# A change to a kernel

A Trainium2 kernel in raw Bass. Each change is traced through the code before it is run; then its result is given, and at the end why.

## The inputs

From the reference program:

~~~python
D_MODEL = 1024
BATCH = 1
SEQ = 1024
DEPTH = 2
DEC_BATCH = 1
DEC_SEQ = 64
PAST_LEN = 1024
CHUNK = 64
D_MIX = D_MODEL
A_WIDTH = D_MIX // 2
A_BLOCKS = 8
A_BLOCK_W = A_WIDTH // A_BLOCKS
CONV_W = 4
LRU_C = 8.0
B_HEAD_DIM = 64
B_WIDTH = D_MIX // 4
B_HEADS = B_WIDTH // B_HEAD_DIM
IDX_HEADS = 8
IDX_DIM = 32
TOPK_MAX = 256
C_HALF = 32
C_HEAD_DIM = 2 * C_HALF
C_WIDTH = D_MIX // 4
C_HEADS = C_WIDTH // C_HEAD_DIM
Q_BLOCK = 128
EPS = 1e-6
IN_SIZES = (A_WIDTH, A_WIDTH, B_WIDTH, B_WIDTH, B_WIDTH, B_WIDTH, IDX_HEADS * IDX_DIM, IDX_DIM, IDX_HEADS,
            C_WIDTH, C_WIDTH, C_WIDTH, C_WIDTH)
D_IN = sum(IN_SIZES)
kernel_name = 'hybrid_rglru_dsa_diffattn_stream_step'
~~~

The reference program's inputs, by name, type and shape:

~~~text
x_prompt: float32 [1, 1024, 1024]
x_sample: float32 [1, 64, 1024]
cache_a_conv: float32 [2, 1, 3, 512]
state_a_h: float32 [2, 1, 512]
cache_b_k: float32 [2, 1, 1024, 4, 64]
cache_b_v: float32 [2, 1, 1024, 4, 64]
cache_b_kidx: float32 [2, 1, 1024, 32]
cache_c_k: float32 [2, 1, 1024, 4, 64]
cache_c_v: float32 [2, 1, 1024, 4, 64]
norm_pre: float32 [2, 1024]
norm_post: float32 [2, 1024]
w_in: float32 [2, 1024, 3368]
w_out: float32 [2, 1024, 1024]
a_conv_w: float32 [2, 4, 512]
a_conv_b: float32 [2, 512]
a_rg_w: float32 [2, 8, 64, 64]
a_rg_b: float32 [2, 512]
a_in_w: float32 [2, 8, 64, 64]
a_in_b: float32 [2, 512]
a_lambda: float32 [2, 512]
c_lam_q1: float32 [2, 32]
c_lam_k1: float32 [2, 32]
c_lam_q2: float32 [2, 32]
c_lam_k2: float32 [2, 32]
c_subln: float32 [2, 64]
~~~

## The kernel

This version passes the check below. Parts that the changes do not touch are left out, as marked.

~~~python
import concourse.bass as bass
from concourse import mybir
from contextlib import ExitStack
DEPTH = 2
P = 128
DM = 1024
KT = DM // P
NPR, NSA = 1024, 64
N = NPR + NSA
NT = 9
SAMPLE = NT - 1
PAST = 1024
AW = 512
AJ = AW // P
TAPS = 4
AXW = (TAPS - 1) + NPR + (TAPS - 1) + NSA
ACW = AXW - (TAPS - 1)
AS0 = NPR + TAPS - 1
HB, DB = 4, 64
HC, DC = 4, 64
CHALF = 32
HI, DI = 8, 32
TOPK = 256
EPS = 1e-6
LRU_C = 8.0
BW = 256
UW = 256
BANK = 512
LOWEST = -3.4028234663852886e38
MASKED = -1e30
UNITS = ["iq", "ik", "ax0", "ax1", "ag0", "ag1", "ck", "cq", "bk", "bq", "bv", "bg", "cv", "cg"]
RING = 2
C_CONVW, C_CONVB, C_RB, C_IB, C_LAM, C_BUF, C_H0 = 0, 16, 20, 24, 28, 32, 44
C_GPRE, C_INIT, C_LAMV, C_SUB = 48, 56, 58, 58 + 4 * CHALF
C_N = C_SUB + DC
def rows(t):
    return P if t < SAMPLE else NSA
def width(t):
    return P * (t + 1) if t < SAMPLE else PAST + NSA
def pieces(w):
    return [(c, min(BANK, w - c)) for c in range(0, w, BANK)]
def even_pieces(w):
    n = -(-w // BANK)
    return [(w // n * i, BANK * i, w // n) for i in range(n)]
TOKENS = [(0, 384), (384, 384), (768, 320)]
FBANKS = 4
GATE = [(0, 364), (364, 364), (728, 363)]
TMG = [(0, 2), (2, 4), (4, 6), (6, 8), (8, 9)]
SCORED = [t for t in range(NT) if width(t) > TOPK]
SC0, _at = {}, 0
for _t in SCORED:
    SC0[_t] = _at
    _at += width(_t)
SCW = _at
IXW = SCW // 2 + N
ORDER = [2, SAMPLE, 3, 0, 1, 4, 5, 6, 7]
BITS = 31
SPLITS = [8, 8, BITS - 16]
FIRST_PROJ = 3
BACKLOG = 4
YTR = 2
def schedule():
    units = [(t, kind, h) for t in ORDER for kind in "CB" for h in range(4)]
    steps = []
    per = 8
    waiting = []
    finish = []
    def qk(i):
        return [("qk", i, m) for m in range(2 if units[i][1] == "C" else 1)]
    def some_proj():
        if not waiting:
            return []
        n, q = waiting.pop(0)
        return [("proj", n, q)] + ([("square", n)] if q == 3 else [])
    steps += qk(0)
    for i, (t, kind, h) in enumerate(units):
        nk = -(-width(t) // P)
        groups = [("tr", i, g) for g in range(-(-nk // 4))]
        nxt = qk(i + 1) if i + 1 < len(units) else []
        fill = []
        if i >= per * (ORDER.index(SAMPLE) + 1) + FIRST_PROJ and (kind == "C" or len(waiting) > BACKLOG):
            fill = some_proj()
        steps += nxt[:1]
        pv = [("pv", i - 1)] if i else []
        if len(groups) == 1:
            steps += pv
        if finish:
            steps.append(("rows", finish.pop(0)))
        steps += nxt[1:] + fill + groups[:1]
        if fill and fill[-1][0] == "square":
            finish.append(fill[-1][1])
        if len(groups) > 1:
            steps += pv
        steps += groups[1:]
        if i % per == YTR and i >= per:
            steps.append(("ytr", i // per - 1))
            waiting += [(i // per - 1, q) for q in range(4)]
    steps.append(("pv", len(units) - 1))
    steps += [("rows", n) for n in finish]
    while waiting:
        f = some_proj()
        steps += f + ([("rows", f[-1][1])] if len(f) > 1 else [])
    steps.append(("ytr", NT - 1))
    waiting += [(NT - 1, q) for q in range(4)]
    while waiting:
        f = some_proj()
        steps += f + ([("rows", f[-1][1])] if len(f) > 1 else [])
    return units, steps
def front():
    def mm(u, s, p):
        return [("mm", u, s, p, k) for k in range(KT)]
    steps = [("xt", 0), ("xt", 1), ("xt", 2)] + mm("iq", 0, 0) + [("xt", 3)] + mm("iq", 1, 0)
    steps += [("xt", 4), ("xt", 5)] + mm("iq", 0, 1) + [("xt", 6), ("xt", 7), ("xt", 8)] + mm("iq", 1, 1)
    steps += mm("iq", 0, 2) + mm("iq", 1, 2)
    for p in range(3):
        steps += mm("ik", 0, p)
    todo = [k for u in UNITS[2:6] for s in range(2) for p in range(3) for k in mm(u, s, p)]
    steps += todo[:KT]
    todo = todo[KT:]
    steps += [("iw",), ("iqs", SCORED[0], 0), ("iqs", SCORED[0], 1)]
    credit = 0.0
    for t in SCORED:
        w = min(width(t), PAST)
        for h in range(HI):
            steps.append(("ix", t, h))
            credit += 0.25 + w / 960 - w / 2400
            if h in (3, 5) and t != SCORED[-1]:
                steps.append(("iqs", SCORED[SCORED.index(t) + 1], h // 4))
            while credit > 0.64 and todo:
                steps.append(todo.pop(0))
                credit -= 0.64
    steps.append(("ixr",))
    steps += todo
    steps += [("ga", j, g, p) for j in range(AJ) for g in range(2) for p in range(3)]
    steps += [k for u in UNITS[6:10] for s in range(2) for p in range(3) for k in mm(u, s, p)]
    return steps + [("tm", u, g) for u in UNITS[10:] for g in range(len(TMG))]
ATT, STEPS = schedule()
FRONT = front()
MAPS = [s for s in STEPS if s[0] == "qk"]
SLOT = {k: n for n, k in enumerate(MAPS)}
RINGJOB = {k: n for n, k in enumerate([("fm",) + s[1:4] if s[0] == "mm" else s for s in FRONT
                                       if s[0] in ("ga", "tm") or (s[0] == "mm" and s[4] == 0)])}
XJOB = {k: n for n, k in enumerate([s for s in FRONT if s[0] in ("xt", "iw", "iqs", "ix", "ixr")])}
UNIT_END = {u: ("fm", u, 1, 2) for u in UNITS[:10]} | {u: ("tm", u, len(TMG) - 1) for u in UNITS[10:]}
UNIT_END["ik"] = ("fm", "ik", 0, 2)
TJOB = {k: n for n, k in enumerate([s for s in STEPS if s[0] in ("tr", "ytr")])}
def groups_of(i):
    return -(-(-(-width(ATT[i][0]) // P)) // 4)
def build(nc, x0, w_in, acst, gate_w, npost, w_out, ckT, kidxT, vcache,
          y, o_k, o_ik, o_v, o_conv, o_h):
    f32, bf16, i32, u16 = mybir.dt.float32, mybir.dt.bfloat16, mybir.dt.int32, mybir.dt.uint16
    ALU = mybir.AluOpType
    ACT = mybir.ActivationFunctionType
    X = mybir.AxisListType.X
    ctx = ExitStack()
    with ctx:
        f32r = mybir.dt.float32r
        room = [nc.sbuf_base]
        def region(name, cols):
            at = (room[0] + 31) // 32 * 32
            room[0] = at + 4 * cols
            return nc.alloc_sbuf_tensor_at(name, [P, cols], f32, offset=at), at
        def rounded(name, cols, at):
            return nc.alloc_sbuf_tensor_at(name, [P, cols], f32r, offset=at)
        def sb(name, cols, dt=f32):
            at = (room[0] + 31) // 32 * 32
            room[0] = at + cols * (2 if dt == bf16 else 4)
            return nc.alloc_sbuf_tensor_at(name, [P, cols], dt, offset=at)
# ... lines 169 to 187 left out
        sm = sb("sm", 256)
        smi = sb("smi", 32, i32)
# ... lines 190 to 202 left out
        tall = r_vg[:, AJ * ACW:2 * AJ * ACW]
        ax = [r_ax[:, j * AXW:(j + 1) * AXW] for j in range(AJ)]
# ... lines 205 to 218 left out
        unsel = {t: ixh[:, SC0[t]:SC0[t] + width(t)] for t in SCORED}
        eqs = ixh[:, SCW:SCW + N]
        eqn = r_ix[:, :].bitcast(u16)[:, SCW + N:SCW + 2 * N]
        sc = {t: r_sc[:, SC0[t]:SC0[t] + width(t)] for t in SCORED}
# ... lines 223 to 234 left out
        cnt, need = sm[:, 104:111], sm[:, 112:119]
        bitf = sm[:, 120:121]
# ... lines 237 to 245 left out
        sso, rso = sm[:, 176:178], sm[:, 178:180]
        hl = sm[:, 184:192].rearrange("p (j g) -> p j g", j=AJ)
        cvl = sm[:, 192:216].rearrange("p (j g c) -> p j g c", j=AJ, g=2)
        lamp = sm[:, 216:217]
        v, smask, cb, kb = smi[:, 0:7], smi[:, 7:14], smi[:, 14:21], smi[:, 21:28]
        bitv = smi[:, 28:29]
        lamjunk = sb("lamjunk", CHALF)
        sub2 = sb("sub2", DC)
        ps = ctx.enter_context(nc.psum_tensor("ps", [P, 8 * BANK], f32))
        slot_ap = [ps[:, 0:3 * BANK], ps[:, 3 * BANK:6 * BANK]]
        tbank = ps[:, 6 * BANK:7 * BANK]
        obank = ps[:, 7 * BANK:7 * BANK + DC]
        mixb = ps[:, 2 * BANK:4 * BANK].rearrange("p (s b) -> p s b", s=2)
        SEMS = []
        def sem(name):
            s = ctx.enter_context(nc.semaphore(name))
            SEMS.append(s)
            return s
# ... lines 264 to 279 left out
        conv_done, cvl_done = sem("conv_done"), sem("cvl_done")
        sp_e, sp_ready = sem("sp_e"), sem("sp_ready")
        dve_step, pool_step = sem("dve_step"), sem("pool_step")
# ... lines 283 to 285 left out
        qc_ready, qb_ready, qp_zero = sem("qc_ready"), sem("qb_ready"), sem("qp_zero")
        decay_done, gx_done = sem("decay_done"), sem("gx_done")
        m2_ready, root_ready = sem("m2_ready"), sem("root_ready")
        u_ready, h_ready, ya_ready = sem("u_ready"), sem("h_ready"), sem("ya_ready")
        hl_ready = sem("hl_ready")
        sel_ready = sem("sel_ready")
        lam_s, lam_e, lam_ready = sem("lam_s"), sem("lam_e"), sem("lam_ready")
        negm_ready, comb_ready = sem("negm_ready"), sem("comb_ready")
        yh_ready, y_ready = sem("yh_ready"), sem("y_ready")
        yT_ready = sem("yT_ready")
        sso_ready, rso_ready, res_ready = sem("sso_ready"), sem("rso_ready"), sem("res_ready")
        xres_in = sem("xres_in")
        kc_in, wo_in, gpost_in = sem("kc_in"), sem("wo_in"), sem("gpost_in")
        stored, y_stored, ik_stored = sem("stored"), sem("y_stored"), sem("ik_stored")
        setup = ctx.enter_context(nc.semaphore("setup"))
        with nc.Block() as block:
            @block.vector
            def _(dve):
# ... lines 304 to 307 left out
                fold = r_xn[:, P:P + DI]
                nc.vector.tensor_tensor(fold, idr[:, 0:DI], idr[:, DI:2 * DI], ALU.add).then_inc(setup, 1)
                dve.wait_ge(setup, 6)
                nc.vector.tensor_tensor(fold, fold, idr[:, 2 * DI:3 * DI], ALU.add).then_inc(setup, 1)
                dve.wait_ge(setup, 7)
                nc.vector.tensor_tensor(fold, fold, idr[:, 3 * DI:4 * DI], ALU.add).then_inc(setup, 1)
                dve.wait_ge(setup, 8)
                for n, m in enumerate((selh, sell)):
# ... lines 316 to 319 left out
            @block.gpsimd
            def _(pool):
                nc.gpsimd.memset(ident[:, :], 0.0).then_inc(setup, 1)
                nc.gpsimd.memset(diagm[:, :], 0.0).then_inc(setup, 1)
                nc.gpsimd.memset(mhalf[:, :], -0.5)
                nc.gpsimd.memset(chunk[:, :], 0.0).then_inc(setup, 1)
                pool.wait_ge(setup, 3)
                nc.gpsimd.memset(chunk[0:64, 64:128], 1.0)
                nc.gpsimd.affine_select(out=ident[:, :], in_=ident[:, :], compare_op=ALU.not_equal, fill=1.0,
                                        base=0, pattern=[[-1, P]], channel_multiplier=1).then_inc(setup, 1)
                nc.gpsimd.affine_select(out=diagm[:, :], in_=diagm[:, :], compare_op=ALU.not_equal, fill=MASKED,
                                        base=0, pattern=[[-1, P]], channel_multiplier=1)
        def on_slot(key, w=3 * BANK, r=P):
            slot = slot_ap[SLOT[key] % 2][0:r, :]
            if ATT[key[1]][0] != SAMPLE and SLOT[key] % 2:
                slot = slot[:, BANK:]
            return slot[:, 0:min(w, slot.shape[1])]
        def wait_filled(eng, key):
            n = SLOT[key]
            eng.wait_ge(filled[n % 2], n // 2 + 1)
        def wait_drained(eng, key):
            n = SLOT[key]
            eng.wait_ge(drained[n % 2], n // 2 + 1)
        def drains(ins, key):
            return ins.then_inc(drained[SLOT[key] % 2], 1)
        def on_ring(key, w=BANK, r=P):
            b = RINGJOB[key] % FBANKS
            return ps[0:r, BANK * b:BANK * b + w]
        def wait_ring_filled(eng, key):
            n = RINGJOB[key]
            eng.wait_ge(ring_filled[n % FBANKS], n // FBANKS + 1)
        def wait_ring_drained(eng, key):
            n = RINGJOB[key]
            eng.wait_ge(ring_drained[n % FBANKS], n // FBANKS + 1)
        def drains_ring(ins, key):
            return ins.then_inc(ring_drained[RINGJOB[key] % FBANKS], 1)
        def wait_unit(eng, u, s):
            for p in range(len(TOKENS)):
                wait_ring_drained(eng, ("fm", u, s, p))
        def on_x(key, w=2 * BANK, r=P):
            b = FBANKS + 2 * (XJOB[key] % 2)
            return ps[0:r, BANK * b:BANK * b + w]
        def wait_x_filled(eng, key):
            n = XJOB[key]
            eng.wait_ge(x_filled[n % 2], n // 2 + 1)
        def wait_x_drained(eng, key):
            n = XJOB[key]
            eng.wait_ge(x_drained[n % 2], n // 2 + 1)
        def drains_x(ins, key):
            return ins.then_inc(x_drained[XJOB[key] % 2], 1)
        def tokens_ready(eng):
            for key in list(RINGJOB)[-FBANKS:]:
                wait_ring_drained(eng, key)
        def sample_v(kt, kind, h):
            col = {"B": 0, "C": 2}[kind] * BW + DB * h
            if kt < PAST // P:
                return vc[:, kt, (0 if kind == "B" else BW) + DB * h:(0 if kind == "B" else BW) + DB * (h + 1)], P
            return vg[0:NSA, SAMPLE, col:col + DB], NSA
# ... lines 378 to 426 left out
        for layer in range(DEPTH):
            x_from = y if layer else x0
            with nc.Block() as block:
                @block.sync
                def _(sp):
                    def load_x(t):
                        r0 = P * t
                        sp.dma_start(xt[t][0:rows(t), :], x_from[r0:r0 + rows(t), :]).then_inc(x_in[t], 16)
                    def load_unit(u):
                        if u >= RING:
                            wait_ring_filled(sp, UNIT_END[UNITS[u - RING]])
                        sp.dma_start(ring[u % RING], w_in[layer, u]).then_inc(w_ready[u % RING], 16)
                    load_x(0)
# ... lines 440 to 455 left out
                    sp.wait_ge(ikf_ready, 1)
                    sp.dma_start(o_ik[layer], ikf[0:DI, :]).then_inc(ik_stored, 16)
                    for u in range(3, len(UNITS)):
                        load_unit(u)
                    wait_ring_filled(sp, UNIT_END[UNITS[-1]])
                    sp.dma_start(kTc, ckT[layer]).then_inc(kc_in, 16)
                    sp.dma_start(vc, vcache[layer]).then_inc(kc_in, 16)
                    sp.wait_ge(cvl_done, 1)
                    sp.dma_start(o_conv[layer], sm[:, 192:216]).then_inc(stored, 16)
                    sp.wait_ge(hl_ready, 1)
                    sp.dma_start(o_h[layer], sm[:, 184:192]).then_inc(stored, 16)
                    wait_unit(sp, "bk", 0)
                    wait_unit(sp, "bk", 1)
                    sp.dma_start(o_k[layer, :, 0:2, :], qk[:, 4:6, :]).then_inc(stored, 16)
                    sp.dma_start(o_k[layer, :, 2:4, :], qk[:, 0:2, :]).then_inc(stored, 16)
                    tokens_ready(sp)
                    for n, c in enumerate((0, 2)):
                        sp.dma_start(o_v[layer, n, 0:NPR].rearrange("(t p) n -> p t n", p=P),
                                     vg[:, 0:SAMPLE, c * BW:(c + 1) * BW]).then_inc(stored, 16)
                        sp.dma_start(o_v[layer, n, NPR:N], vg[0:NSA, SAMPLE, c * BW:(c + 1) * BW]).then_inc(stored, 16)
                    last = max(i for i, (t, _, _) in enumerate(ATT) if t == SAMPLE)
                    def finish(n):
                        t = ORDER[n]
                        r, r0 = rows(t), P * t
                        if n >= 1:
                            sp.wait_ge(res_ready, n)
                        sp.dma_start(xres[0:r, :], x_from[r0:r0 + r, :]).then_inc(xres_in, 16)
                    def store(n):
                        t = ORDER[n]
                        r, r0 = rows(t), P * t
                        sp.wait_ge(res_ready, n + 1)
                        sp.dma_start(y[r0:r0 + r, :], res[0:r, :]).then_inc(y_stored, 16)
# ... lines 488 to 495 left out
                    sp.wait_ge(stored, 16 * 8)
                    sp.wait_ge(ik_stored, 16)
                @block.gpsimd
                def _(pool):
                    steps = [0]
                    def link(ins):
                        steps[0] += 1
                        ins.then_inc(pool_step, 1)
                        pool.wait_ge(pool_step, steps[0])
                    nc.gpsimd.memset(r_res[:, :], 0.0).then_inc(wg_zero, 1)
                    for t in range(NT):
                        r = rows(t)
                        pool.wait_ge(ss_ready, t + 1)
                        link(nc.gpsimd.tensor_scalar(rsx[0:r, t:t + 1], ssx[0:r, t:t + 1], 1.0 / DM, EPS,
                                                     ALU.mult, ALU.add))
                        nc.gpsimd.tensor_tensor(rsx[0:r, t:t + 1], rsx[0:r, t:t + 1], mhalf[0:r, 0:1],
                                                ALU.pow).then_inc(rs_ready, 1)
                    pool.wait_ge(cst_in, 16)
                    link(nc.gpsimd.tensor_scalar(sub2[:, :], cst[:, C_SUB:C_SUB + DC],
                                                 cst[:, C_INIT + 1:C_INIT + 2], None, ALU.mult))
                    wait_unit(pool, "ax1", 0)
                    wait_unit(pool, "ax1", 1)
                    for j in range(AJ):
                        nc.gpsimd.tensor_copy(cvl[:, j, 0, :], ax[j][:, NPR:NPR + 3])
                        ins = nc.gpsimd.tensor_copy(cvl[:, j, 1, :], ax[j][:, AXW - 3:AXW])
                    ins.then_inc(cvl_done, 1)
                    for j in range(AJ):
                        wait_ring_drained(pool, ("ga", j, 1, 2))
                        nc.gpsimd.tensor_tensor(ac[j], ac[j], tw[2 * (j % 2) + 1], ALU.mult).then_inc(gx_done, 1)
                        q = ax[j][:, 0:ACW]
                        pool.wait_ge(tanh_ready, j + 1)
                        nc.gpsimd.tensor_scalar(q, q, 1.0, None, ALU.add).then_inc(ez1_ready, 1)
                        pool.wait_ge(ez1_ready, j + 1)
                        nc.gpsimd.tensor_tensor(q, q, tw[2 * (j % 2)], ALU.mult).then_inc(decay_done, 1)
                    pool.wait_ge(gx_done, AJ)
                    pool.wait_ge(root_ready, 1)
                    for j in range(AJ):
                        nc.gpsimd.tensor_tensor(ac[j], ac[j], tw[j], ALU.mult).then_inc(u_ready, 1)
                    for j in range(AJ):
                        pool.wait_ge(h_ready, 2 * j + 2)
                        if j == 0:
                            wait_unit(pool, "ag1", 0)
                            wait_unit(pool, "ag1", 1)
                        nc.gpsimd.tensor_tensor(ag[:, j, 0:NPR], ag[:, j, 0:NPR], tw[j][:, 0:NPR], ALU.mult)
                        nc.gpsimd.tensor_tensor(ag[:, j, NPR:N], ag[:, j, NPR:N], tw[j][:, AS0:ACW],
                                                ALU.mult).then_inc(ya_ready, 1)
                    pool.wait_ge(sel_ready, len(SCORED))
                    nc.gpsimd.memset(qpc, 0.0)
                    nc.gpsimd.memset(qpb, 0.0).then_inc(qp_zero, 1)
                    pool.wait_ge(qp_zero, 1)
                    for u in ("cq", "bq"):
                        wait_unit(pool, u, 0)
                        wait_unit(pool, u, 1)
                    def pad_c(n):
                        t, r = ORDER[n], rows(ORDER[n])
# ... lines 551 to 620 left out
                def _(act):
# ... lines 622 to 633 left out
                    def evac_fm(u, s, p):
                        key = ("fm", u, s, p)
                        wait_ring_filled(act, key)
                        c0, cn = TOKENS[p]
                        src = on_ring(key, cn)
                        if u == "iq":
                            nc.scalar.activation(iq3[0][:, s, c0:c0 + cn], src, ACT.Copy).then_inc(high_ready, 1)
                            return
                        if u == "ik":
                            ins = nc.scalar.activation(ikf[0:DI, c0:c0 + cn], src[0:DI, :], ACT.Copy)
                            if p == len(TOKENS) - 1:
                                ins.then_inc(ikf_ready, 1)
                            nc.scalar.activation(iwT[:, c0:c0 + cn], src[3 * DI:3 * DI + HI, :], ACT.Copy)
                            nc.scalar.activation(iks[0:3 * DI, c0:c0 + cn], src[0:3 * DI, :], ACT.Copy)\
                              .then_inc(high_ready, 1)
                            return
                        if u[:2] == "ax":
                            j = 2 * int(u[2]) + s
                            pn = min(cn, NPR - c0)
                            ins = nc.scalar.activation(ax[j][:, 3 + c0:3 + c0 + pn], src[:, 0:pn], ACT.Copy)
                            if pn < cn:
                                ins = nc.scalar.activation(ax[j][:, AXW - NSA:AXW], src[:, pn:cn], ACT.Copy)
                        elif u[:2] == "ag":
                            j = 2 * int(u[2]) + s
                            ins = nc.scalar.activation(ag[:, j, c0:c0 + cn], src, ACT.Silu)
                        else:
                            scale = {"cq": CHALF ** -0.5, "bq": DB ** -0.5}.get(u, 1.0)
                            ins = nc.scalar.activation(qk[:, QK0[u] + s, c0:c0 + cn], src, ACT.Copy, scale=scale)
                        drains_ring(ins, key)
                    def weights_out():
                        key = ("iw",)
                        wait_x_filled(act, key)
                        nc.scalar.activation(sm[:, 32:32 + SAMPLE * HI], on_x(key, SAMPLE * HI), ACT.Copy)
                        drains_x(nc.scalar.activation(sm[0:NSA, 32 + SAMPLE * HI:32 + NT * HI],
                                                      on_x(key, NT * HI)[0:NSA, SAMPLE * HI:NT * HI], ACT.Copy), key)
                    def stack_out(t, half):
                        key = ("iqs", t, half)
                        r = rows(t)
                        wait_x_filled(act, key)
                        if t in SCORED[2:] and half == 0:
                            wait_x_filled(act, ("ix", SCORED[SCORED.index(t) - 2], HI - 1))
                        src = on_x(key).rearrange("p (g n) -> p g n", g=2)[:, :, 0:2 * r]\
                            .rearrange("p g (c n) -> p g c n", c=2)
                        drains_x(nc.scalar.activation(iqs4[SCORED.index(t) % 2][:, 2 * half:2 * half + 2, :, 0:r], src,
                                                      ACT.Copy), key)
# ... lines 679 to 694 left out
                    def gate_out(j, g, p):
# ... lines 696 to 702 left out
                        drains_ring(nc.scalar.activation(tw[b + g][:, c0:c0 + cn], on_ring(key, cn), ACT.Sigmoid,
                                                         bias=bias), key)
                        if (g, p) != (1, len(GATE) - 1):
                            return
                        if j == 0:
                            act.wait_ge(sp_ready, 1)
                            act.wait_ge(cvl_done, 1)
                        for q in range(len(GATE)):
                            wait_ring_drained(act, ("ga", j, 0, q))
                        act.wait_ge(conv_done, j + 1)
                        nc.scalar.activation(ax[j][:, 0:ACW], tw[b], ACT.Exp, scale=nsp8[:, j:j + 1]).then_inc(ez_ready, 1)
                        act.wait_ge(ez_ready, j + 1)
                        nc.scalar.activation(tw[b], tw[b], ACT.Tanh, scale=sp4[:, j:j + 1]).then_inc(tanh_ready, 1)
                    def rows_out(u, g):
                        key = ("tm", u, g)
                        t0, t1 = TMG[g]
                        wait_ring_filled(act, key)
                        if u == UNITS[10] and g == 0:
                            act.wait_ge(ya_ready, AJ)
                            act.wait_ge(hl_ready, 1)
                        r = rows(t0)
                        c = VG0[u] * BW
                        src = on_ring(key, (t1 - t0) * BW, r).rearrange("p (t n) -> p t n", n=BW)
                        fn = ACT.Silu if u[1] == "g" else ACT.Copy
                        drains_ring(nc.scalar.activation(vg[0:r, t0:t1, c:c + BW], src, fn), key)
                    n = 0
                    for s in FRONT:
                        if s[0] == "mm" and s[4] == KT - 1:
                            evac_fm(s[1], s[2], s[3])
                            if s[1:4] == ("ck", 1, 0):
                                act.wait_ge(m2_ready, AJ)
                                nc.scalar.activation(tall, tall, ACT.Sqrt, scale=-1.0).then_inc(root_ready, 1)
                        elif s[0] == "iw":
                            weights_out()
                        elif s[0] == "iqs":
                            stack_out(s[1], s[2])
                        elif s[0] in ("ix", "ixr"):
                            relu_out(s, n)
# ... lines 741 to 743 left out
                        elif s[0] == "tm":
                            rows_out(s[1], s[2])
                    act.wait_ge(sel_ready, len(SCORED))
                    nmap = 0
                    for s in STEPS:
# ... lines 749 to 782 left out
                def _(dve):
                    steps = [0]
                    def link(ins):
                        steps[0] += 1
                        ins.then_inc(dve_step, 1)
                        dve.wait_ge(dve_step, steps[0])
# ... lines 789 to 798 left out
                    def scale_x(t):
                        r = rows(t)
                        dve.wait_ge(rs_ready, t + 1)
                        vec.tensor_scalar(xt[t][0:r, :], xt[t][0:r, :], rsx[0:r, t:t + 1], None,
                                          ALU.mult).then_inc(xs_ready, 1)
# ... lines 804 to 881 left out
                            ins = vec.scalar_tensor_tensor(new, src, iw[0:NSA, SAMPLE, h:h + 1], new, ALU.mult, ALU.add)
                        if h < HI - 1:
                            link(ins)
                    ins.then_inc(rl_used, 1)
                    n += 1
                    dve.wait_ge(rl_used, n)
                    for t in SCORED:
                        if t != SAMPLE:
                            vec.memset(sc[t][0:64, width(t) - 64:width(t)], LOWEST)
                    def count(bound, last_inc):
                        for c, t in enumerate(SCORED):
                            b = bound if isinstance(bound, float) else bound[0:rows(t), c:c + 1]
                            ins = vec.tensor_scalar(unsel[t][0:rows(t), :], sc[t][0:rows(t), :], b, None,
                                                    ALU.is_ge, ALU.add, accum_out=cnt[0:rows(t), c:c + 1])
                        return ins
                    dve.wait_ge(ik_stored, 16)
                    vec.memset(unsel[SAMPLE][NSA:P, :], 0.0)
                    link(vec.memset(bitf, float(2 ** 30)))
                    vec.tensor_copy(bitv, bitf)
                    vec.memset(v, 0)
                    link(count(0.0, None))
                    link(vec.tensor_scalar(smask, cnt, float(TOPK), -1.0, ALU.is_lt, ALU.mult))
                    def search(rounds):
                        base = steps[0]
                        per = 4
                        with dve.Fori(0, rounds) as i:
                            vec.scalar_tensor_tensor(cb, v, bitv, smask, ALU.bitwise_or, ALU.bitwise_xor)\
                               .then_inc(dve_step, 1)
                            dve.wait_ge(dve_step, i * per + (base + 1))
                            count(cb.bitcast(f32), None).then_inc(dve_step, 1)
                            dve.wait_ge(dve_step, i * per + (base + 2))
                            vec.tensor_scalar(kb, cnt, float(TOPK), bitf, ALU.is_ge, ALU.mult).then_inc(dve_step, 1)
                            dve.wait_ge(dve_step, i * per + (base + 3))
                            vec.tensor_tensor(v, v, kb, ALU.bitwise_or)
                            vec.tensor_scalar(bitv, bitf, 0.5, None, ALU.mult)
                            vec.tensor_scalar(bitf, bitf, 0.5, None, ALU.mult).then_inc(dve_step, 1)
                            dve.wait_ge(dve_step, i * per + (base + 4))
                        steps[0] = base + per * rounds
                    search(SPLITS[0])
                    dve.wait_ge(pads, 1)
                    for j in range(AJ):
                        wait_unit(dve, "ax%d" % (j // 2), j % 2)
                        wcol = [cst[:, C_CONVW + AJ * k + j:C_CONVW + AJ * k + j + 1] for k in range(TAPS)]
                        link(vec.tensor_scalar(ac[j], ax[j][:, 0:ACW], wcol[0], cst[:, C_CONVB + j:C_CONVB + j + 1],
                                               ALU.mult, ALU.add))
                        for k in range(1, TAPS):
                            ins = vec.scalar_tensor_tensor(ac[j], ax[j][:, k:k + ACW], wcol[k], ac[j], ALU.mult, ALU.add)
                            if k < TAPS - 1:
                                link(ins)
                        ins.then_inc(conv_done, 1)
                    search(SPLITS[1])
                    dve.wait_ge(decay_done, AJ)
                    dve.wait_ge(gx_done, AJ)
                    for j in range(AJ):
                        q = ax[j][:, 0:ACW]
                        vec.scalar_tensor_tensor(tw[j], q, -2.0, q, ALU.add, ALU.mult).then_inc(m2_ready, 1)
                    for j in range(AJ):
                        q = ax[j][:, 0:ACW]
                        ins = vec.tensor_scalar(q, q, -1.0, 1.0, ALU.mult, ALU.add)
                    link(ins)
                    for j in range(AJ):
                        a = ax[j][:, 0:ACW]
                        dve.wait_ge(u_ready, j + 1)
                        vec.tensor_tensor_scan(tw[j][:, 0:NPR], a[:, 0:NPR], ac[j][:, 0:NPR], 0.0, ALU.mult, ALU.add)\
                           .then_inc(h_ready, 1)
                        vec.tensor_tensor_scan(tw[j][:, AS0:ACW], a[:, AS0:ACW], ac[j][:, AS0:ACW],
                                               cst[:, C_H0 + j:C_H0 + j + 1], ALU.mult, ALU.add).then_inc(h_ready, 1)
                    dve.wait_ge(h_ready, 2 * AJ)
                    for j in range(AJ):
                        vec.tensor_copy(hl[:, j, 0:1], tw[j][:, NPR - 1:NPR])
                        ins = vec.tensor_copy(hl[:, j, 1:2], tw[j][:, ACW - 1:ACW])
                    ins.then_inc(hl_ready, 1)
                    search(SPLITS[2])
                    link(vec.tensor_tensor(cb, v, smask, ALU.bitwise_xor))
                    thr = cb.bitcast(f32)
                    for c, t in enumerate(SCORED):
                        r, w = rows(t), width(t)
                        ins = vec.tensor_scalar(unsel[t][0:r, :], sc[t][0:r, :], thr[0:r, c:c + 1], None,
                                                ALU.is_gt, ALU.add, accum_out=cnt[0:r, c:c + 1])
                    link(ins)
# ... lines 962 to 1013 left out
                    def wait_free(key):
                        n = SLOT[key]
                        if n >= 2:
                            pe.wait_ge(drained[n % 2], n // 2)
                    def fills(ins, key):
                        ins.then_inc(filled[SLOT[key] % 2], 1)
                    def wait_ring_free(key):
                        n = RINGJOB[key]
                        if n >= FBANKS:
                            pe.wait_ge(ring_drained[n % FBANKS], n // FBANKS)
                    def fills_ring(ins, key):
                        ins.then_inc(ring_filled[RINGJOB[key] % FBANKS], 1)
                    def wait_x_free(key):
                        n = XJOB[key]
                        if n >= 2:
                            pe.wait_ge(x_drained[n % 2], n // 2)
                    def fills_x(ins, key):
                        ins.then_inc(x_filled[XJOB[key] % 2], 1)
                    def transpose_x(t):
                        r = rows(t)
                        key = ("xt", t)
                        wait_x_free(key)
                        pe.wait_ge(xs_ready, t + 1)
                        for k in range(KT):
                            ins = nc.tensor.transpose(on_x(key)[:, P * k:P * k + r], xt[t][0:r, P * k:P * (k + 1)],
                                                      ident[0:r, 0:r])
                        fills_x(ins, key)
                    def unit_in(u):
                        n = UNITS.index(u)
                        pe.wait_ge(w_ready[n % RING], 16 * (n // RING + 1))
                        return ring[n % RING]
# ... lines 1045 to 1060 left out
                    def head_weights():
                        key = ("iw",)
                        for p in range(len(TOKENS)):
                            wait_ring_drained(pe, ("fm", "ik", 0, p))
                        wait_x_free(key)
                        for t in range(NT):
                            ins = nc.tensor.transpose(on_x(key)[0:rows(t), HI * t:HI * (t + 1)],
                                                      iwT[:, P * t:P * t + rows(t)], ident[0:HI, 0:HI])
                        fills_x(ins, key)
# ... lines 1070 to 1080 left out
                    def index(t, h):
                        key = ("ix", t, h)
                        if h == 0:
                            wait_x_drained(pe, ("iqs", t, 0))
                            wait_x_drained(pe, ("iqs", t, 1))
                        wait_x_free(key)
                        q = iqs4[SCORED.index(t) % 2][:, h % 4, h // 4, :]
                        keys = iks if t < SAMPLE else ikcs
                        for c0, b0, cn in even_pieces(min(width(t), PAST)):
                            ins = nc.tensor.matmul(on_x(key)[:, b0:b0 + cn], q, keys[:, c0:c0 + cn], start=True, stop=True)
                        fills_x(ins, key)
                    def index_rest():
                        key = ("ixr",)
                        wait_x_free(key)
                        for h in range(HI):
                            q = iqs4[SCORED.index(SAMPLE) % 2][:, h % 4, h // 4, :]
                            ins = nc.tensor.matmul(on_x(key)[:, NSA * h:NSA * (h + 1)], q, iks[:, NPR:N],
                                                   start=True, stop=True)
                        fills_x(ins, key)
                    def gates(j, g, p):
                        key = ("ga", j, g, p)
                        c0, cn = GATE[p]
                        if (j, g, p) == (0, 0, 0):
                            pe.wait_ge(wg_in, 32)
                        if (g, p) == (0, 0):
                            pe.wait_ge(conv_done, j + 1)
                        wait_ring_free(key)
                        fills_ring(nc.tensor.matmul(on_ring(key, cn), wg[:, j, g, :], ac[j][:, c0:c0 + cn],
                                                    start=True, stop=True), key)
# ... lines 1110 to 1251 left out
def kernel(x_prompt, x_sample, cache_a_conv, state_a_h, cache_b_k, cache_b_v, cache_b_kidx, cache_c_k, cache_c_v,
# ... lines 1253 to 1258 left out
    L = DEPTH
# ... lines 1260 to 1267 left out
    def cols(name):
        a, n = col[name]
        return w[..., a:a + n]
# ... lines 1271 to 1278 left out
    def channels(a, n):
        return np.asarray(a).reshape(L, n, AJ, P).transpose(0, 3, 1, 2)
# ... lines 1281 to 1292 left out
    def heads_first(a):
        return np.asarray(a).reshape(L, PAST, 2, P).transpose(0, 3, 2, 1)
# ... lines 1295 to 1310 left out
    args = [nc.dram_tensor(n, a.shape, mybir.dt.float32, kind="ExternalInput").ap() for n, a in arrays.items()]
    args += [nc.dram_tensor(n, s, mybir.dt.float32, kind="ExternalOutput").ap() for n, s in outs.items()]
# ... lines 1313 to 1321 left out
    def group(g):
        s = slice(0, NPR) if g == 0 else slice(NPR, N)
        return [c(o_conv[g]), c(o_h[g]), c(o_k[0][:, None, s]), c(o_v[0][:, None, s]), c(o_ik[:, None, s]),
                c(o_k[1][:, None, s]), c(o_v[1][:, None, s])]
    return tuple([c(y[None, 0:NPR]), c(y[None, NPR:N])] + group(0) + group(1))
~~~

## The check

Each version is built for the chip and then run in the instruction-level simulator with its race detector on. The run must end, and the outputs must be finite and agree with the reference within bounds. A version can fail by a data race, a semaphore race, a deadlock, NaN or inf, wrong values, a read of memory that it has not written, or a refusal by the build. The simulator fills memory that was never written with NaN and refuses most reads of bytes that still belong to an earlier tile. The race detector takes semaphore waits and drains, with what follows from them, as order. Queue order serves between TensorE's matmuls and transposes, except in the row-tile case below; on another engine it does not order a compute instruction's write after an earlier compute instruction's read, whatever the distance. It also counts as data races, when nothing orders them, two engines on one PSUM bank and 32-partition quadrant, reads included; two matmuls from different row tiles of one tiling mode into one bank and quadrant; and two Pool instructions in which different Q7 cores both read or both write the same 16 partitions, the cores being counted from each operand's start partition. A wait on an engine's compute instruction covers its earlier compute instructions. Most reads of SBUF or PSUM bytes last written under another tensor's name are refused, padding included.

## Change 1, to the kernel above

~~~diff
--- before.py
+++ after.py
@@ -28,7 +28,7 @@
 BANK = 512
 LOWEST = -3.4028234663852886e38
 MASKED = -1e30
-UNITS = ["iq", "ik", "ax0", "ax1", "ag0", "ag1", "ck", "cq", "bk", "bq", "bv", "bg", "cv", "cg"]
+UNITS = ["iq", "ik", "ax0", "ax1", "ck", "cq", "ag0", "ag1", "bk", "bq", "bv", "bg", "cv", "cg"]
 RING = 2
 C_CONVW, C_CONVB, C_RB, C_IB, C_LAM, C_BUF, C_H0 = 0, 16, 20, 24, 28, 32, 44
 C_GPRE, C_INIT, C_LAMV, C_SUB = 48, 56, 58, 58 + 4 * CHALF
@@ -46,6 +46,8 @@
 FBANKS = 4
 GATE = [(0, 364), (364, 364), (728, 363)]
 TMG = [(0, 2), (2, 4), (4, 6), (6, 8), (8, 9)]
+GATES_AT = [3, 5, 7, 9]
+ROOT_AT = 15
 SCORED = [t for t in range(NT) if width(t) > TOPK]
 SC0, _at = {}, 0
 for _t in SCORED:
@@ -53,9 +55,14 @@
     _at += width(_t)
 SCW = _at
 IXW = SCW // 2 + N
+COUNTS_AT = [6, 8, 10] + list(range(11, 11 + 28))
 ORDER = [2, SAMPLE, 3, 0, 1, 4, 5, 6, 7]
 BITS = 31
-SPLITS = [8, 8, BITS - 16]
+SPLITS = [5, 3, BITS - 8]
+ACT_TILES = [6, 7, SAMPLE]
+DVE_TILES = [t for t in SCORED if t not in ACT_TILES]
+ND = len(DVE_TILES)
+NS = len(SCORED)
 FIRST_PROJ = 3
 BACKLOG = 4
 YTR = 2
@@ -114,6 +121,16 @@
     steps += mm("iq", 0, 2) + mm("iq", 1, 2)
     for p in range(3):
         steps += mm("ik", 0, p)
+    def after_piece(done):
+        new = []
+        if done in GATES_AT:
+            j = GATES_AT.index(done)
+            new += [("ga", j, g, p) for g in range(2) for p in range(3)]
+        if done in COUNTS_AT:
+            new.append(("count", COUNTS_AT.index(done)))
+        if done == ROOT_AT:
+            new.append(("root",))
+        return new
     todo = [k for u in UNITS[2:6] for s in range(2) for p in range(3) for k in mm(u, s, p)]
     steps += todo[:KT]
     todo = todo[KT:]
@@ -130,10 +147,20 @@
                 steps.append(todo.pop(0))
                 credit -= 0.64
     steps.append(("ixr",))
-    steps += todo
-    steps += [("ga", j, g, p) for j in range(AJ) for g in range(2) for p in range(3)]
-    steps += [k for u in UNITS[6:10] for s in range(2) for p in range(3) for k in mm(u, s, p)]
-    return steps + [("tm", u, g) for u in UNITS[10:] for g in range(len(TMG))]
+    todo += [k for u in UNITS[6:10] for s in range(2) for p in range(3) for k in mm(u, s, p)]
+    done = 0
+    for k in todo:
+        steps.append(k)
+        if k[4] < KT - 1:
+            continue
+        done += 1
+        steps += after_piece(done)
+    for u in UNITS[10:]:
+        for g in range(len(TMG)):
+            steps.append(("tm", u, g))
+            done += 1
+            steps += after_piece(done)
+    return steps
 ATT, STEPS = schedule()
 FRONT = front()
 MAPS = [s for s in STEPS if s[0] == "qk"]
@@ -249,6 +276,9 @@
         lamp = sm[:, 216:217]
         v, smask, cb, kb = smi[:, 0:7], smi[:, 7:14], smi[:, 14:21], smi[:, 21:28]
         bitv = smi[:, 28:29]
+        limit, kbf, maskf = sm[:, 224:227], sm[:, 228:231], sm[:, 232:235]
+        sti = sb("sti", 16, i32)
+        maski = smi[:, 29:32]
         lamjunk = sb("lamjunk", CHALF)
         sub2 = sb("sub2", DC)
         ps = ctx.enter_context(nc.psum_tensor("ps", [P, 8 * BANK], f32))
@@ -289,6 +319,7 @@
         u_ready, h_ready, ya_ready = sem("u_ready"), sem("h_ready"), sem("ya_ready")
         hl_ready = sem("hl_ready")
         sel_ready = sem("sel_ready")
+        cand_ready, act_counted = sem("cand_ready"), sem("act_counted")
         lam_s, lam_e, lam_ready = sem("lam_s"), sem("lam_e"), sem("lam_ready")
         negm_ready, comb_ready = sem("negm_ready"), sem("comb_ready")
         yh_ready, y_ready = sem("yh_ready"), sem("y_ready")
@@ -713,6 +744,13 @@
                         nc.scalar.activation(ax[j][:, 0:ACW], tw[b], ACT.Exp, scale=nsp8[:, j:j + 1]).then_inc(ez_ready, 1)
                         act.wait_ge(ez_ready, j + 1)
                         nc.scalar.activation(tw[b], tw[b], ACT.Tanh, scale=sp4[:, j:j + 1]).then_inc(tanh_ready, 1)
+                    def count_out(n):
+                        act.wait_ge(cand_ready, n + 1)
+                        for t in ACT_TILES:
+                            c, r = SCORED.index(t), rows(t)
+                            nc.scalar.activation(unsel[t][0:r, :], sc[t][0:r, :], ACT.Sign, scale=-1.0,
+                                                 bias=cb.bitcast(f32)[0:r, c:c + 1],
+                                                 accum_out=cnt[0:r, c:c + 1]).then_inc(act_counted, 1)
                     def rows_out(u, g):
                         key = ("tm", u, g)
                         t0, t1 = TMG[g]
@@ -729,9 +767,11 @@
                     for s in FRONT:
                         if s[0] == "mm" and s[4] == KT - 1:
                             evac_fm(s[1], s[2], s[3])
-                            if s[1:4] == ("ck", 1, 0):
-                                act.wait_ge(m2_ready, AJ)
-                                nc.scalar.activation(tall, tall, ACT.Sqrt, scale=-1.0).then_inc(root_ready, 1)
+                        elif s[0] == "root":
+                            act.wait_ge(m2_ready, AJ)
+                            nc.scalar.activation(tall, tall, ACT.Sqrt, scale=-1.0).then_inc(root_ready, 1)
+                        elif s[0] == "count":
+                            count_out(s[1])
                         elif s[0] == "iw":
                             weights_out()
                         elif s[0] == "iqs":
@@ -885,39 +925,6 @@
                     ins.then_inc(rl_used, 1)
                     n += 1
                     dve.wait_ge(rl_used, n)
-                    for t in SCORED:
-                        if t != SAMPLE:
-                            vec.memset(sc[t][0:64, width(t) - 64:width(t)], LOWEST)
-                    def count(bound, last_inc):
-                        for c, t in enumerate(SCORED):
-                            b = bound if isinstance(bound, float) else bound[0:rows(t), c:c + 1]
-                            ins = vec.tensor_scalar(unsel[t][0:rows(t), :], sc[t][0:rows(t), :], b, None,
-                                                    ALU.is_ge, ALU.add, accum_out=cnt[0:rows(t), c:c + 1])
-                        return ins
-                    dve.wait_ge(ik_stored, 16)
-                    vec.memset(unsel[SAMPLE][NSA:P, :], 0.0)
-                    link(vec.memset(bitf, float(2 ** 30)))
-                    vec.tensor_copy(bitv, bitf)
-                    vec.memset(v, 0)
-                    link(count(0.0, None))
-                    link(vec.tensor_scalar(smask, cnt, float(TOPK), -1.0, ALU.is_lt, ALU.mult))
-                    def search(rounds):
-                        base = steps[0]
-                        per = 4
-                        with dve.Fori(0, rounds) as i:
-                            vec.scalar_tensor_tensor(cb, v, bitv, smask, ALU.bitwise_or, ALU.bitwise_xor)\
-                               .then_inc(dve_step, 1)
-                            dve.wait_ge(dve_step, i * per + (base + 1))
-                            count(cb.bitcast(f32), None).then_inc(dve_step, 1)
-                            dve.wait_ge(dve_step, i * per + (base + 2))
-                            vec.tensor_scalar(kb, cnt, float(TOPK), bitf, ALU.is_ge, ALU.mult).then_inc(dve_step, 1)
-                            dve.wait_ge(dve_step, i * per + (base + 3))
-                            vec.tensor_tensor(v, v, kb, ALU.bitwise_or)
-                            vec.tensor_scalar(bitv, bitf, 0.5, None, ALU.mult)
-                            vec.tensor_scalar(bitf, bitf, 0.5, None, ALU.mult).then_inc(dve_step, 1)
-                            dve.wait_ge(dve_step, i * per + (base + 4))
-                        steps[0] = base + per * rounds
-                    search(SPLITS[0])
                     dve.wait_ge(pads, 1)
                     for j in range(AJ):
                         wait_unit(dve, "ax%d" % (j // 2), j % 2)
@@ -929,7 +936,72 @@
                             if k < TAPS - 1:
                                 link(ins)
                         ins.then_inc(conv_done, 1)
-                    search(SPLITS[1])
+                    for t in SCORED:
+                        if t != SAMPLE:
+                            vec.memset(sc[t][0:64, width(t) - 64:width(t)], LOWEST)
+                    def count(bound, tiles):
+                        for t in tiles:
+                            c = SCORED.index(t)
+                            b = bound if isinstance(bound, float) else bound[0:rows(t), c:c + 1]
+                            ins = vec.tensor_scalar(unsel[t][0:rows(t), :], sc[t][0:rows(t), :], b, None,
+                                                    ALU.is_ge, ALU.add, accum_out=cnt[0:rows(t), c:c + 1])
+                        return ins
+                    dve.wait_ge(ik_stored, 16)
+                    vec.memset(unsel[SAMPLE][NSA:P, :], 0.0)
+                    link(vec.memset(bitf, float(2 ** 30)))
+                    vec.tensor_copy(bitv, bitf)
+                    vec.memset(v, 0)
+                    for t in ACT_TILES:
+                        c = SCORED.index(t)
+                        vec.memset(limit[:, c - ND:c - ND + 1], float(width(t) - 2 * TOPK))
+                    vec.memset(maskf[:, 0:1], 65535.0)
+                    vec.memset(maskf[:, 1:2], 2147418112.0)
+                    link(vec.memset(maskf[:, 2:3], 65536.0))
+                    link(vec.tensor_copy(maski, maskf))
+                    link(count(0.0, SCORED))
+                    link(vec.tensor_scalar(smask, cnt, float(TOPK), -1.0, ALU.is_lt, ALU.mult))
+                    rounds_done = [0]
+                    def search(rounds):
+                        base, first = steps[0], rounds_done[0]
+                        per = 4
+                        with dve.Fori(0, rounds) as i:
+                            vec.scalar_tensor_tensor(cb, v, bitv, smask, ALU.bitwise_or, ALU.bitwise_xor)\
+                               .then_inc(cand_ready, 1)
+                            dve.wait_ge(cand_ready, i + (first + 1))
+                            count(cb.bitcast(f32), DVE_TILES).then_inc(dve_step, 1)
+                            dve.wait_ge(dve_step, i * per + (base + 1))
+                            vec.tensor_scalar(kb[:, 0:ND], cnt[:, 0:ND], float(TOPK), bitf, ALU.is_ge, ALU.mult)
+                            dve.wait_ge(act_counted, i * len(ACT_TILES) + len(ACT_TILES) * (first + 1))
+                            vec.tensor_tensor(kbf, cnt[:, ND:NS], limit, ALU.is_le).then_inc(dve_step, 1)
+                            dve.wait_ge(dve_step, i * per + (base + 2))
+                            vec.tensor_scalar(kb[:, ND:NS], kbf, bitf, None, ALU.mult).then_inc(dve_step, 1)
+                            dve.wait_ge(dve_step, i * per + (base + 3))
+                            vec.tensor_tensor(v, v, kb, ALU.bitwise_or)
+                            vec.tensor_scalar(bitv, bitf, 0.5, None, ALU.mult)
+                            vec.tensor_scalar(bitf, bitf, 0.5, None, ALU.mult).then_inc(dve_step, 1)
+                            dve.wait_ge(dve_step, i * per + (base + 4))
+                        steps[0] = base + per * rounds
+                        rounds_done[0] = first + rounds
+                    def settle():
+                        va, sa = v[:, ND:NS], smask[:, ND:NS]
+                        low, high, one, two, ca = (sti[:, 3 * q:3 * q + 3] for q in range(5))
+                        m16, mhi, carry = (maski[:, q:q + 1].to_broadcast([P, 3]) for q in range(3))
+                        link(vec.tensor_tensor(low, va, m16, ALU.bitwise_and))
+                        link(vec.tensor_scalar(low, low, 1.0, None, ALU.add))
+                        link(vec.tensor_tensor(one, low, carry, ALU.bitwise_and))
+                        link(vec.tensor_tensor(low, low, m16, ALU.bitwise_and))
+                        link(vec.tensor_tensor(high, va, mhi, ALU.bitwise_and))
+                        link(vec.tensor_tensor(high, high, one, ALU.add))
+                        link(vec.tensor_tensor(two, high, low, ALU.bitwise_or))
+                        link(vec.tensor_tensor(cb[:, ND:NS], two, sa, ALU.bitwise_xor))
+                        link(count(cb.bitcast(f32), ACT_TILES))
+                        link(vec.tensor_scalar(ca, cnt[:, ND:NS], float(TOPK), -1.0, ALU.is_ge, ALU.mult))
+                        link(vec.tensor_tensor(two, two, va, ALU.bitwise_xor))
+                        link(vec.tensor_tensor(two, two, ca, ALU.bitwise_and))
+                        link(vec.tensor_tensor(va, va, two, ALU.bitwise_xor))
+                        link(vec.tensor_scalar(ca, va, 8388608.0, -1.0, ALU.is_ge, ALU.mult))
+                        link(vec.tensor_tensor(va, va, ca, ALU.bitwise_and))
+                    search(SPLITS[0])
                     dve.wait_ge(decay_done, AJ)
                     dve.wait_ge(gx_done, AJ)
                     for j in range(AJ):
@@ -939,6 +1011,7 @@
                         q = ax[j][:, 0:ACW]
                         ins = vec.tensor_scalar(q, q, -1.0, 1.0, ALU.mult, ALU.add)
                     link(ins)
+                    search(SPLITS[1])
                     for j in range(AJ):
                         a = ax[j][:, 0:ACW]
                         dve.wait_ge(u_ready, j + 1)
@@ -952,6 +1025,7 @@
                         ins = vec.tensor_copy(hl[:, j, 1:2], tw[j][:, ACW - 1:ACW])
                     ins.then_inc(hl_ready, 1)
                     search(SPLITS[2])
+                    settle()
                     link(vec.tensor_tensor(cb, v, smask, ALU.bitwise_xor))
                     thr = cb.bitcast(f32)
                     for c, t in enumerate(SCORED):
~~~

### Trace

1. The hunks in order.
- `UNITS`: `ck`, `cq` move ahead of `ag0`, `ag1`. This changes the w_in load order and the `RINGJOB` numbers.
- New `GATES_AT = [3, 5, 7, 9]` and `ROOT_AT = 15`.
- New `COUNTS_AT` of 3 + 28 = 31 entries, `SPLITS = [5, 3, 23]`, `ACT_TILES = [6, 7, 8]`, `DVE_TILES = [2, 3, 4, 5]`, ND = 4, NS = 7.
- `front()`: `after_piece(done)` puts "ga", "count" and "root" steps between projection pieces.
- Storage: `limit`, `kbf`, `maskf` in `sm` columns 224 to 234, `maski` in `smi` 29 to 31, and `sti`, 16 i32 columns.
- Semaphores: `cand_ready`, `act_counted`.
- ACT: `count_out`, and "root" in place of the test on `("ck", 1, 0)`.
- DVE: convolution moves ahead of the LOWEST memsets and the search. The counts are split with ACT, `settle` is added, and `search(SPLITS[1])` moves.

2. Bounds of the new storage. `sm` is 256 wide and `limit`, `kbf`, `maskf` end at 235. `smi` is 32 wide and `maski` ends at 32; `bitv` ends at 29. `sti` uses five groups of three, 15 of 16 columns, for 64 bytes. `cnt[:, ND:NS]` is three columns, the width of `limit`. This closes.

3. How many pieces are left when `after_piece` starts counting? `todo` holds `UNITS[2:6]` = ax0, ax1, ck, cq: 24 pieces of 8 matmuls, 192 in all. `steps += todo[:KT]` takes piece 0 and leaves 184. In the index loop each head adds `0.25 + w / 960 - w / 2400`, which is 0.25 + 0.000625 w. For w = 384, 512, 640, 768, 896, 1024, 1024 that gives 0.49, 0.57, 0.65, 0.73, 0.81, 0.89, 0.89, sum 5.03. Over 8 heads it is 40.24. At 0.64 a pop, 62 pops use 39.68 and leave 0.56, under the threshold with a margin that rounding cannot move. So 62 matmuls are popped.

4. The next matmul is number 8 + 62 = 70, piece 8, k = 6. Pieces 0 to 5 are ax0. Pieces 6, 7, 8 are ax1 s = 0, and 9, 10, 11 are ax1 s = 1. Therefore done = 1 is ("ax1", 0, 2), done = 2 is ("ax1", 1, 0), done = 3 is ("ax1", 1, 1), and done = 4 is ("ax1", 1, 2). With 16 piece ends left of the first four units, 24 of the next four and 20 "tm" groups, done ends at 60. All 31 counts (last at 38), the root at 15 and the gates are emitted, so none is lost.

5. Gate j = 0 is emitted at done = 3, before the matmuls of ("ax1", 1, 2). Is anything in the gate dependent on that piece? PE side: `pe.wait_ge(conv_done, j + 1)` with j = 0 needs convolution 0. DVE runs it after `wait_unit(dve, "ax0", 0)`, pieces 0 to 2, drained earlier. The DVE now does the convolution before any search. The PE side closes.

6. ACT side, `gate_out(0, 1, 2)`. Some of it is left out, but after the Sigmoid the printed lines are:
`if j == 0: act.wait_ge(sp_ready, 1); act.wait_ge(cvl_done, 1)`.
`cvl_done` is incremented only by Pool, `ins.then_inc(cvl_done, 1)`, which follows `wait_unit(pool, "ax1", 0)` and `wait_unit(pool, "ax1", 1)`. The latter waits for all three pieces of ax1 s = 1, including ("fm", "ax1", 1, 2).

7. The semaphore number for that wait. Ring jobs: iq 6 and ik 3 are 0 to 8, pieces 0 to 10 are 9 to 19, the six gates of j = 0 are 20 to 25, and piece 11 is job 26. `wait_ring_drained` asks `ring_drained[2] >= 26 // 4 + 1 = 7`. Jobs on bank 2 are 2, 6, 10, 14, 18, 22, 26; the seventh drain is job 26's own. Can another job stand in? The next on that bank is job 30, which PE fills only after `ring_drained[2] >= 7`. No.

8. Who drains job 26? `evac_fm` for "ax" ends in `drains_ring(ins, key)` on a `nc.scalar.activation`, so ACT does. ACT walks `for s in FRONT`, and piece 11's last matmul stands after all six "ga" steps of j = 0. The line that dispatches "ga" is left out (lines 741 to 743), yet `gate_out` is defined in this block with no deferral printed, and its place in the ring order follows FRONT.

9. The cycle: ACT stops in `gate_out(0, 1, 2)` at `act.wait_ge(cvl_done, 1)`. Pool stops in `wait_unit(pool, "ax1", 1)`, short of `cvl_done`. The missing drain is ACT's evacuation of job 26, behind the wait on the same in-order instruction stream. PE can fill job 26, since job 22 (gate j = 0, g = 0, p = 2) has drained by then, but nobody empties it. The architecture overview in the Trainium skill gives each engine its own instruction stream, synchronised only through semaphores, so ACT cannot pass its own wait.

10. Was the wait met before the change? There, all of `todo` came first and the gates after it, so ax1 was evacuated before `gate_out`. Placing the gate at 3 rather than at 4 or later removes that. The wait guards the Exp written to `ax[j][:, 0:ACW]`, from which `cvl` copies columns NPR to NPR+2.

11. The remaining places. `cand_ready` counts 1 to 31 across the three searches through `rounds_done`. `act_counted` rises by 3 per round, and DVE waits for 3(i + first + 1), so rounds balance. ACT's read of `cb` is covered by `cand_ready` and finishes before the next `cb` write, because `act_counted` is awaited first. The unlinked write of `kb[:, 0:ND]` is covered by the increment on the `kbf` instruction after it, since a wait on an engine's compute instruction covers its earlier compute instructions.

12. Candidate test on ACT: Sign of (bound − score) summed is below-count minus above-count. With no ties, at least 256 at or above the bound means sum ≤ width − 512, which is `limit`. Ties are left to `settle`. Its 16-bit split keeps the add of 1.0 to `low` exact in fp32. The DVE's first `act_counted` wait cannot be met either, since `count_out(0)` comes at done = 6, beyond the stall. That adds to the stall rather than preceding it.

13. Forecast. The stall in steps 6 to 9 is met in layer 0 on every schedule, because it depends only on step order and semaphore totals. No earlier certain fault appears in the printed lines; aliasing of `tw` and `ac` with other regions is left out and stays a small doubt about an earlier race. The expected result is a deadlock among ACT, Pool and, through them, DVE and PE.

Verdict before the run: it deadlocks (chance of passing: 3 in 100).

### Result

The version deadlocked.

~~~text
DeadlockException: Deadlock detected!
simulate(): machine quiescent with 45 timeline(s) still parked — deadlock:
  core 0 I-159: parked on SemWait { wait: SyncWait { sync_type: semaphore, id: 102, ant_name: Some("ring_filled2"), wait_mode: sem_ge_imm, wait_value: Some(13), wait_reg: None }, receive_overhead_ns: 0 }
  core 0 I-2139: parked on SemWait { wait: SyncWait { sync_type: semaphore, id: 106, ant_name: Some("ring_drained2"), wait_mode: sem_ge_imm, wait_value: Some(7), wait_reg: None }, receive_overhead_ns: 7 }
  core 0 I-285: parked on SemWait { wait: SyncWait { sync_type: semaphore, id: 106, ant_name: Some("ring_drained2"), wait_mode: sem_ge_imm, wait_value: Some(7), wait_reg: None }, receive_overhead_ns: 35 }
[cut]
~~~

## Trying a fix

Steps 6 to 9 found this: one of the two `ring_drained2` waits for 7 fits Pool waiting for job 26; `ring_filled2` at 13 is SP awaiting job 50, further on. `GATES_AT` must place gate 0 after piece 4.

~~~diff
--- before.py
+++ after.py
@@ -47,5 +47,5 @@
 GATE = [(0, 364), (364, 364), (728, 363)]
 TMG = [(0, 2), (2, 4), (4, 6), (6, 8), (8, 9)]
-GATES_AT = [3, 5, 7, 9]
+GATES_AT = [4, 5, 7, 9]
 ROOT_AT = 15
 SCORED = [t for t in range(NT) if width(t) > TOPK]
~~~

At 4, ACT evacuates ("ax1", 1, 2) before `gate_out(0, 1, 2)`, so Pool can raise `cvl_done`. The 31 counts still come by done = 38; five precede `m2_ready`, three reach 15, and "root" follows the last of these. `ya_ready` is asked for only at 41, after ag1 ends at 28. Left-out aliasing, the earlier evacuation of ck and cq, and the untried Sign counts with `settle` remain the risk. Chance of passing: 70 in 100.

The patched version passed the check.

The run confirms that gate 0 at done = 4 ends the deadlock and that the check passes; the patched version was not run on a chip. The patch cures the fault and gives up gate 0's start one piece earlier. Two corrections: "must" is too strong, since raising `cvl_done` once per j, with Pool and ACT each waiting per j only for what that j needs, would also break this cycle, and "piece 4" is done = 4, piece 11. DVE's `wait_unit` at j = 3 also fits those waits for 7.

## Why change 1 failed

The rule, from the code: an engine may not wait for an increment that depends on its own later instruction. The Trainium skill's page "Debugging Trainium Hangs" lists unsatisfiable semaphore waits as a cause of hangs. Before the change, `steps += todo` ahead of the gates protected the same wait. A chip would hang too (not run).

The trace in hindsight. The forecast was right. Steps 3 to 9 decided it, and their recount holds. One false step, 12: "That adds to the stall". DVE parks earlier, in the convolution at j = 3 on `wait_unit` for ax1, s = 1, so it never enters the search or reaches its first `act_counted` wait. Step 8 rested on the left-out dispatch of "ga"; the deadlock fits ACT not deferring it. The aliasing doubt in step 13 caused no reported failure, and the patched version passed.

To carry over. When work is moved earlier in an interleaved step list, check for each wait in the moved handler whether the increment depends on a step that the same engine performs later in the list, especially one increment that stands for a whole batch.
